# A change to a kernel

A Trainium2 kernel in Tile for eight cores. Each change is traced through the code before it is run; then its result is given, and at the end why.

## The inputs

From the reference program:

~~~python
D_MODEL = 1024
BATCH = 1
SEQ = 2048
DEPTH = 1
GRID_W = 64
CTX_LEN = 256
MIX_W = D_MODEL
HEAD_DIM = 64
GDN_W = MIX_W // 2
HGRN_W = MIX_W - GDN_W
GDN_HEADS = GDN_W // HEAD_DIM
HGRN_HEADS = HGRN_W // HEAD_DIM
CONV_W = 3
CHUNK = 64
D_FF = 4 * D_MODEL
N_MOD = 6
EPS = 1e-6
LB_FLOOR = 1e-30
IN_SIZES = (3 * GDN_W, GDN_W, 4 * GDN_HEADS, HGRN_W, HGRN_W, HGRN_W, HGRN_W, HGRN_W)
N_IN = 4 * GDN_W + 4 * GDN_HEADS + 5 * HGRN_W
kernel_name = 'hybrid_gdn_hgrn2_prefix_dit'
_drawn_inputs = setup_float32
def setup_float32(seed: int = 0) -> dict:
    key = jax.random.key(0)
    ks = jax.random.split(key, 20)
    nrm = lambda k, shape, s: jax.random.normal(k, shape, jnp.float32) * s
    x = nrm(ks[0], (BATCH, SEQ, D_MODEL), 1.0)
    c = nrm(ks[1], (BATCH, D_MODEL), 1.0)
    ctx = nrm(ks[2], (BATCH, CTX_LEN, D_MODEL), 1.0)
    c_ctx = nrm(ks[3], (D_MODEL,), 1.0)
    w_mod = nrm(ks[4], (DEPTH, D_MODEL, N_MOD * D_MODEL), D_MODEL ** -0.5)
    b_mod = nrm(ks[5], (DEPTH, N_MOD * D_MODEL), 0.02)
    norm1_g = 1.0 + nrm(ks[6], (DEPTH, D_MODEL), 0.05)
    norm2_g = 1.0 + nrm(ks[7], (DEPTH, D_MODEL), 0.05)
    w_in = nrm(ks[8], (DEPTH, D_MODEL, N_IN), D_MODEL ** -0.5)
    conv_w = nrm(ks[9], (DEPTH, CONV_W, 3 * GDN_W), CONV_W ** -0.5)
    a_log = jnp.log(jax.random.uniform(ks[10], (DEPTH, 2, GDN_HEADS), jnp.float32, 1.0, 16.0))
    dt_bias = jnp.log(jnp.expm1(jax.random.uniform(ks[11], (DEPTH, 2, GDN_HEADS), jnp.float32, 1e-3, 1e-1)))
    gdn_norm_g = 1.0 + nrm(ks[12], (DEPTH, HEAD_DIM), 0.05)
    hgrn_norm_g = 1.0 + nrm(ks[13], (DEPTH, HEAD_DIM), 0.05)
    lb_logits = nrm(ks[14], (DEPTH, 2, HGRN_W), 0.5)
    w_out = nrm(ks[15], (DEPTH, MIX_W, D_MODEL), MIX_W ** -0.5)
    w_mlp1 = nrm(ks[16], (DEPTH, D_MODEL, D_FF), D_MODEL ** -0.5)
    w_mlp2 = nrm(ks[17], (DEPTH, D_FF, D_MODEL), D_FF ** -0.5)
    final_g = 1.0 + nrm(ks[18], (D_MODEL,), 0.05)
    return {'x': x, 'c': c, 'ctx': ctx, 'c_ctx': c_ctx, 'w_mod': w_mod, 'b_mod': b_mod,
            'norm1_g': norm1_g, 'norm2_g': norm2_g, 'w_in': w_in, 'conv_w': conv_w,
            'a_log': a_log, 'dt_bias': dt_bias, 'gdn_norm_g': gdn_norm_g, 'hgrn_norm_g': hgrn_norm_g,
            'lb_logits': lb_logits, 'w_out': w_out, 'w_mlp1': w_mlp1, 'w_mlp2': w_mlp2, 'final_g': final_g}
def setup_float32(seed=0):
    import zlib
    import numpy as np
    out = dict(_drawn_inputs(seed))
    spreads = {}
    factors = {'ctx': 6.992, 'c_ctx': 5.646, 'gdn_norm_g': 3.738, 'hgrn_norm_g': 4.815}
    for name, (base, spread) in spreads.items():
        noise = np.random.default_rng([zlib.crc32(name.encode()), seed]).standard_normal(out[name].shape)
        drawn = base * np.exp(spread * noise) if base else spread * noise
        out[name] = __import__('jax').numpy.asarray(drawn.astype(out[name].dtype))
    for name, factor in factors.items():
        out[name] = (out[name] * factor).astype(out[name].dtype)
    return out
def setup_inputs():
    return {k: jnp.asarray(v).astype(jnp.bfloat16) for k, v in setup_float32(0).items()}
~~~

## The kernel

This version passes the check below. Parts that the changes do not touch are left out, as marked.

~~~python
import numpy as np
import ml_dtypes
import concourse.bass as bass
from concourse import mybir
F32 = mybir.dt.float32
BF = mybir.dt.bfloat16
U16 = mybir.dt.uint16
AF = mybir.ActivationFunctionType
OP = mybir.AluOpType
PS = bass.MemoryType.PSUM
EPS = 1e-6
ALLG = [list(range(8))]
NCH = 36
C_ID, C_LST, C_INC, C_ALL, C_INCL, C_NEG, C_STR, C_LV, C_HM, C_DIAG, C_DUP, C_ONE = (
    0, 128, 256, 384, 512, 576, 640, 704, 1088, 1472, 1536, 1664)
C_TOT = 1792
def input_shard_spec():
    ax = ("core_a", "core_b", "hbm")
    return {
        "x": (None, ax, None),
        "ctx": (None, ax, None),
    }
def _consts():
    c = np.zeros((128, C_TOT), np.float32)
    i64 = np.arange(64)
    c[:, C_ID:C_ID + 128] = np.eye(128)
    lst_f = (i64[:, None] > i64[None, :]).astype(np.float32)
    inc_f = (i64[:, None] <= i64[None, :]).astype(np.float32)
    c[0:64, C_LST:C_LST + 64] = lst_f
    c[64:128, C_LST + 64:C_LST + 128] = lst_f.T
# ... lines 31 to 37 left out
    c[64:128, C_NEG:C_NEG + 64] = (1 - inc_f.T) * -30000.0
    st_f = (i64[:, None] < i64[None, :]).astype(np.float32)
    c[0:64, C_STR:C_STR + 64] = -st_f
    c[64:128, C_STR:C_STR + 64] = -st_f.T
    j, i = i64[:, None], i64[None, :]
    for l in range(6):
        b = 1 << l
# ... lines 45 to 67 left out
def kernel(tc, ins, outs):
    nc = tc.nc
    out = outs[0]
    V, S, T, G = nc.vector, nc.scalar, nc.tensor, nc.gpsimd
# ... lines 72 to 74 left out
    SW = 4616
    def mm(o, lhsT, rhs, start=True, stop=True):
        return T.matmul(o, lhsT=lhsT, rhs=rhs, start=start, stop=stop, skip_group_check=True)
    def bc(ap, shape):
        return ap.to_broadcast(shape)
# ... lines 80 to 82 left out
    with es:
        cp = es.enter_context(tc.tile_pool(name="cst", bufs=1))
        sp = es.enter_context(tc.tile_pool(name="slots", bufs=1))
        pjp = es.enter_context(tc.tile_pool(name="pj", bufs=2, space=PS))
        pgp = es.enter_context(tc.tile_pool(name="pg", bufs=5, space=PS))
        chp = es.enter_context(tc.tile_pool(name="ch", bufs=1, space=PS))
        pring = chp.tile([128, 8, 64], F32, name="pring")
        def ps(name="ps"):
            return pgp.tile([128, 512], F32, name=name, tag="ps")
        def pj(name="pj"):
            return pjp.tile([128, 512], F32, name=name, tag="pj")
        def slot(i, name):
            return sp.tile([128, SW], BF, name=name, tag=f"s{i}")
        def fview(t):
            return t[:, 0:4608].bitcast(F32)
        xp = es.enter_context(ExitStack())
        P1 = tc.tile_pool(name="p1", bufs=1)
        cst = cp.tile([128, C_TOT], BF, name="cst")
        S.dma_start(out=cst[:], in_=c_dram[:, :])
        ident = cst[:, C_ID:C_ID + 128]
        LST = cst[:, C_LST:C_LST + 128]
        ALLB = cst[:, C_ALL:C_ALL + 128]
        vecs = cp.tile([38, 128], BF, name="vecs")
        modA = cp.tile([128, 8, 4], F32, name="modA")
        modB = cp.tile([128, 8, 4], F32, name="modB")
        moA = cp.tile([128, 4], F32, name="moA")
        moB = cp.tile([128, 4], F32, name="moB")
        mA = modA[:].rearrange("p r t -> p (r t)").rearrange("p (m k s) -> p m k s", m=2, k=8)
        mB = modB[:].rearrange("p r t -> p (r t)").rearrange("p (m k) -> p m k", m=4)
        vcol = cp.tile([128, 38], F32, name="vcol")
        sc = cp.tile([128, 8, 2], BF, name="sc")
        s1 = cp.tile([128, 8, 2], F32, name="s1")
        sh1 = cp.tile([128, 8, 2], BF, name="sh1")
        s2 = cp.tile([128, 8], F32, name="s2")
        cb = cp.tile([128, 10], F32, name="cb")
        ncb = cp.tile([128, 10], F32, name="ncb")
        gn = cp.tile([128, 1], BF, name="gn")
        gnf = cp.tile([128, 1], F32, name="gnf")
        al = cp.tile([128, 2], BF, name="al")
        lnq = cp.tile([128, 1], F32, name="lnq")
        epsc = cp.tile([128, 1], F32, name="epsc")
        cw = cp.tile([3, 192], BF, name="cw")
        cwc = cp.tile([128, 6], F32, name="cwc")
        diag = cp.tile([128, 3, 128], BF, name="diag")
        diagv = cp.tile([64, 3, 64], BF, name="diagv")
        selt = cp.tile([128, 4], F32, name="selt")
        mf = cp.tile([128, 3, 128], F32, name="mf")
        small = cp.tile([128, 16], F32, name="small")
        V.memset(epsc[:], EPS)
        V.memset(lnq[0:64, :], 0.0)
        V.memset(lnq[64:128, :], float(np.log(0.125)))
        p1 = P1.__enter__()
        xTa = p1.tile([128, 8, 1024], BF, name="xTa")
        xTb = p1.tile([128, 8, 1280], BF, name="xTb")
        wl = p1.tile([128, 8, 608], BF, name="wl")
        wc = p1.tile([128, 8, 608], BF, name="wc")
        P0 = tc.tile_pool(name="p0", bufs=1)
        p0 = P0.__enter__()
        win = p0.tile([128, 8, 608], BF, name="win")
        wm = p0.tile([128, 8, 256], BF, name="wm")
        xs = p0.tile([128, 3, 1024], BF, name="xs")
        xTo = [p0.tile([128, 8, n], BF, name=f"xTo{n}") for n in (128, 160)]
        xn = p0.tile([128, 3, 1024], BF, name="xn")
        sy = nc.sync
        xv = ins["x"][0].rearrange("(t p) d -> p t d", p=128)
        sy.dma_start(out=xs[:, 0, :], in_=xv[:, 0])
        for r, ap in ((16, ins["c"][0, :]), (24, ins["c_ctx"][:]), (0, ins["norm1_g"][0, :]), (8, ins["norm2_g"][0, :])):
# ... lines 150 to 159 left out
        for j, off in ((8, 4128), (0, 512), (1, 0), (2, 1024), (3, 1536), (6, 3616), (7, 2080), (4, 2592), (5, 3104)):
            sy.dma_start(out=win[:, :, j * 64:j * 64 + 64], in_=wv[:, :, bass.ds(pid * 64 + off, 64)])
            if j == 8:
                sy.dma_start(out=selt[64:96, :], in_=sel_dram[bass.ds(pid, 1), :, :].rearrange("a r c -> (a r) c"))
                for d in range(2):
                    h = slice(d * 64, d * 64 + 64)
                    sy.dma_start(out=al[h, 0:1], in_=bc(ins["a_log"][0, d:d + 1, bass.ds(pid, 1)], [64, 1]))
                    sy.dma_start(out=al[h, 1:2], in_=bc(ins["dt_bias"][0, d:d + 1, bass.ds(pid, 1)], [64, 1]))
        for a in range(3):
            off = (512, 0, 1024)[a]
            sy.dma_start(out=cw[:, a * 64:a * 64 + 64], in_=ins["conv_w"][0][:, bass.ds(pid * 64 + off, 64)])
        sy.dma_start(out=gn[0:64, :], in_=ins["hgrn_norm_g"][0, :].rearrange("(p o) -> p o", o=1))
        sy.dma_start(out=gn[64:128, :], in_=ins["gdn_norm_g"][0, :].rearrange("(p o) -> p o", o=1))
        def norm_tile(t):
            n = 128 if t < 2 else 32
            junk = p0.tile([128, 1024], BF, name="junk")
            S.activation(junk[0:n, :], xs[0:n, t, :], AF.Square, accum_out=small[0:n, t:t + 1])
            S.activation(small[0:n, 4 + t:5 + t], small[0:n, t:t + 1], AF.Ln, scale=1.0 / 1024, bias=epsc[0:n, :])
            S.activation(small[0:n, 8 + t:9 + t], small[0:n, 4 + t:5 + t], AF.Exp, scale=-0.5)
            V.tensor_scalar(xn[0:n, t, :], xs[0:n, t, :], small[0:n, 8 + t:9 + t], None, op0=OP.mult)
            pt = pgp.tile([128, 8, 128], BF, name="pt", tag="ps")
            for k in range(8):
                T.transpose(pt[:, k, 0:n], xn[0:n, t, k * 128:k * 128 + 128], ident[0:n, 0:n])
            dst = xTo[0][:] if t == 0 else (xTo[1][:, :, 0:128] if t == 1 else xTo[1][:, :, 128:160])
            V.tensor_copy(dst, pt[:, :, 0:n])
        norm_tile(0)
        pv = ps()
        mm(pv[:, 0:38], vecs[:, :], ident[0:38, 0:38])
        V.tensor_copy(vcol[:], pv[:, 0:38])
        cc_ = cp.tile([128, 16], F32, name="cc_")
        S.activation(cc_[:], vcol[:, 16:32], AF.Exp, scale=-1.0)
        V.tensor_scalar(cc_[:], cc_[:], 1.0, None, op0=OP.add)
        V.reciprocal(cc_[:], cc_[:])
        V.tensor_tensor(sc[:].rearrange("p k s -> p s k"), cc_[:].rearrange("p (s k) -> p s k", s=2),
                        vcol[:, 16:32].rearrange("p (s k) -> p s k", s=2), op=OP.mult)
        pm = ps()
# ... lines 196 to 198 left out
        V.tensor_tensor(moA[:].rearrange("p (t s) -> p t s", s=2), pm[:, 0:4].rearrange("p (t s) -> p t s", s=2),
                        bc(vcol[:, 32:34].unsqueeze(2), [128, 2, 2]), op=OP.add)
        norm_tile(1)
        norm_tile(2)
        with tc.collective(replica_groups=ALLG, shared_outs=[xTa[:], modA[:], xTb[:]], sems=3) as cc:
# ... lines 204 to 211 left out
            cc.wait_inc(r2, 16, acquire=[xTb[:]])
        V.scalar_tensor_tensor(s1[:], mA[:, 1], 1.0, bc(vcol[:, 0:8].unsqueeze(2), [128, 8, 2]), op0=OP.add, op1=OP.mult)
        V.tensor_copy(sh1[:], mA[:, 0])
        for c0, c1 in ((512, 608), (0, 128), (128, 256), (256, 512)):
            for k in range(8):
                V.tensor_scalar(wl[:, k, c0:c1], win[:, k, c0:c1], s1[:, k, 0:1], None, op0=OP.mult)
        for k in range(8):
            S.activation(wc[:, k, :], win[:, k, :], AF.Copy, scale=s1[:, k, 1:2])
        pb = ps()
        for ti in range(5):
            m = 128 if ti < 4 else 96
            for k in range(8):
                mm(pb[0:m, ti * 2:ti * 2 + 2], win[:, k, ti * 128:ti * 128 + m], sh1[:, k, :], k == 0, k == 7)
        V.tensor_copy(cb[0:96, 8:10], pb[0:96, 8:10])
        V.tensor_copy(cb[:, 0:8], pb[:, 0:8])
        V.tensor_scalar(ncb[:, 0:8], cb[:, 0:8], -1.0, None, op0=OP.mult)
        P0.__exit__(None, None, None)
        pcw = ps()
        mm(pcw[:, 0:3], cw[:, 0:128], ident[0:3, 0:3])
# ... lines 231 to 233 left out
        for a in range(3):
            G.tensor_scalar(diag[:, a, :], ident, cwc[:, a:a + 1], None, op0=OP.mult)
            G.tensor_scalar(diagv[:, a, :], ident[0:64, 0:64], cwc[0:64, 3 + a:4 + a], None, op0=OP.mult)
        G.tensor_copy(mf[:, 0, :], cst[:, C_INC:C_INC + 128])
        G.tensor_copy(mf[:, 1, :], LST)
        G.tensor_copy(mf[:, 2, :], ALLB)
        G.tensor_copy(gnf[:], gn[:])
        TP = tc.tile_pool(name="tmp", bufs=2, side="right")
        tp = TP.__enter__()
        S0 = slot(0, "abt")
        abt = fview(S0)
        S1, S2, S3, S4, S5, S6, S7, S8, S9 = (slot(i, f"slot{i}") for i in range(1, 10))
        zkq_l, zkq_c = S1[:, 0:2050], S1[:, 2050:2308]
        zv_l, zv_c = S1[0:64, 2308:4358], S1[0:64, 4358:4616]
        kqn = S2[0:64, 0:4608].rearrange("p (n t) -> p n t", t=128)
        kqc, vh = S3[:, 0:2304], S3[:, 2304:4608]
        Ks, q2 = S4[:, 0:2304], S4[:, 2304:4352]
        UN = S5[:, 0:4608].rearrange("p (n t) -> p n t", t=128)
        ch = lambda ap: ap.rearrange("p (n t) -> p n t", t=64)
        kd, CT = ch(S6[:, 0:2304]), ch(S6[:, 2304:4608])
        QKT, PT = ch(S7[:, 0:2048]), ch(S7[:, 2048:4096])
        dec, EG = ch(S8[:, 0:2304]), ch(S8[:, 2304:4352])
        SG, gate = ch(S9[:, 0:2304]), S9[:, 2304:4352]
        for z, n in ((zkq_l, 2050), (zkq_c, 258), (zv_l, 2050), (zv_c, 258)):
            G.memset(z[:, 0:1], 0.0)
            G.memset(z[:, n - 1:n], 0.0)
        xg = (xTa[:].rearrange("p r (k t) -> p r k t", k=8), xTb[:].rearrange("p r (k t) -> p r k t", k=8))
        def tpos(g):
            return 0 if g == 4 else 256 + 512 * g
        def proj_ctx(ti, al_=pj):
            m = 128 if ti < 4 else 96
            p = al_("pjc")
            for k in range(8):
                mm(p[0:m, 0:256], wc[:, k, ti * 128:ti * 128 + m], xg[1][:, :, k, 128:160], k == 0, k == 7)
            return p
        def proj_row(ti, u, i, al_=pj):
            m = 128 if ti < 4 else 96
            p = al_("pjr")
            for k in range(8):
                mm(p[0:m, :], wl[:, k, ti * 128:ti * 128 + m], xg[u][:, 4 * i:4 * i + 4, k, 0:128], k == 0, k == 7)
            return p
        def proj_col(ti, g):
            p = pj("pjq")
            pv_ = p[:].rearrange("p (c r u a) -> p c r u a", c=16, u=2, a=2)
            for u in range(2):
                for k in range(8):
                    rhs = xg[u][:, :, k, 0:128].rearrange("p r (a c) -> p c r a", c=64)[:, 16 * g:16 * g + 16]
                    mm(pv_[:, :, :, u, :], wl[:, k, ti * 128:ti * 128 + 128], rhs, k == 0, k == 7)
            return p
        def rowdst(ap, u, i):
            return ap.rearrange("p (r u t) -> p r u t", u=2, t=128)[:, 4 * i:4 * i + 4, u, :]
        def rt(ap):
            return ap.rearrange("p (r t) -> p r t", t=128)
        ROW = ((0, 0), (0, 1), (1, 0), (1, 1))
        GR = (4, 0, 1, 2, 3)
        MS = tc.manual_schedule(engines={mybir.EngineType.Activation})
        MS.__enter__()
        for u, i in ROW:
            p = proj_row(4, u, i, ps)
            V.tensor_scalar(rowdst(abt[64:96, 256:2304], u, i), rt(p[64:96, :]), cb[64:96, 8:9], None, op0=OP.add)
            S.activation(rowdst(gate[0:64, :], u, i), rt(p[0:64, :]), AF.Identity, bias=cb[0:64, 8:9])
        p = proj_ctx(4, ps)
        V.tensor_scalar(abt[64:96, 0:256], p[64:96, 0:256], cb[64:96, 9:10], None, op0=OP.add)
        pg = ps()
        pgv = pg[:, 0:72].rearrange("p (n a) -> p n a", a=2)
        for n in range(NCH):
            for d in range(2):
                mm(pgv[d * 64:d * 64 + 64, n, :], abt[64:96, n * 64:n * 64 + 64], selt[64:96, 2 * d:2 * d + 2])
        g2 = cp.tile([128, 2, NCH], F32, name="g2")
        g2t = cp.tile([128, 2, NCH], F32, name="g2t")
        logg = cp.tile([128, NCH], F32, name="logg")
        beta = cp.tile([128, NCH], F32, name="beta")
        alf = cp.tile([128, 2], F32, name="alf")
        e3 = cp.tile([128, 3, NCH], F32, name="e3")
        neg = cp.tile([128, NCH], F32, name="neg")
        gst = cp.tile([128, NCH], F32, name="gst")
        V.tensor_copy(alf[:], al[:])
        V.tensor_scalar(g2[:, 0, :], pgv[:, :, 0], alf[:, 1:2], None, op0=OP.add)
        V.tensor_scalar(g2[:, 1, :], pgv[:, :, 1], -1.0, None, op0=OP.mult)
        V.scalar_tensor_tensor(g2t[:], g2[:], -1.0, g2[:], op0=OP.mult, op1=OP.max)
        S.activation(g2t[:], g2t[:], AF.Exp, scale=-1.0)
        S.activation(g2t[:], g2t[:], AF.Ln, bias=1.0)
        V.scalar_tensor_tensor(g2[:], g2[:], 0.0, g2t[:], op0=OP.max, op1=OP.add)
        S.activation(alf[:, 0:1], alf[:, 0:1], AF.Exp)
        V.tensor_scalar(logg[:], g2[:, 0, :], alf[:, 0:1], -1.0, op0=OP.mult, op1=OP.mult)
        S.activation(beta[:], g2[:, 1, :], AF.Exp, scale=-1.0)
        p3 = ps()
        for a in range(3):
            mm(p3[:, a * NCH:a * NCH + NCH], mf[:, a, :], logg[:])
        S.activation(e3[:], p3[:, 0:3 * NCH].rearrange("p (a n) -> p a n", a=3), AF.Exp)
        V.tensor_scalar(neg[:], e3[:, 0, :], -1.0, None, op0=OP.mult)
        def steporder(dst, src):
            V.tensor_copy(dst[0:64, :], src[0:64, :])
            V.tensor_copy(dst[64:128, 0:4], src[64:128, 0:4][:, ::-1])
            V.tensor_copy(dst[64:128, 4:NCH], src[64:128, 4:NCH][:, ::-1])
        steporder(gst, e3[:, 2, :])
        i64 = ident[0:64, 0:64]
        j64 = ident[64:128, 64:128]
        halves = (slice(0, 64), slice(64, 128))
        BATCH = ((0, 4), (4, 12), (28, 36), (12, 20), (20, 28))
        def c3(ap, nb):
            return ap.rearrange("p (n t) -> p n t", n=nb)
        def fl(ap):
            return ap.rearrange("p n t -> p (n t)")
        for u, i in ROW:
            p = proj_row(0, u, i, ps)
            V.tensor_scalar(rowdst(zkq_l[:, 1:2049], u, i), rt(p[:]), cb[:, 0:1], None, op0=OP.add)
        p = proj_ctx(0, ps)
        V.tensor_scalar(zkq_c[:, 1:257], p[:, 0:256], cb[:, 1:2], None, op0=OP.add)
        for c0, c1 in BATCH:
            nb = c1 - c0
            w = nb * 64
            Gt = tp.tile([128, 512], BF, name="Gt")
            G.tensor_tensor(c3(Gt[:, 0:w], nb), bc(cst[:, C_INCL:C_INCL + 64].unsqueeze(1), [128, nb, 64]),
                            bc(logg[:, c0:c1].unsqueeze(2), [128, nb, 64]), op=OP.mult)
            p = ps("dd")
            mm(p[:, 0:w], LST, Gt[:, 0:w], True, False)
            mm(p[:, 0:w], ident, bc(cst[:, C_NEG:C_NEG + 64].unsqueeze(1), [128, nb, 64]), False, True)
            S.activation(fl(dec[:, c0:c1, :]), p[:, 0:w], AF.Exp)
            if c0:
                pe = ps("eg")
                mm(pe[:, 0:w], ALLB, Gt[:, 0:w])
                S.activation(fl(EG[:, c0 - 4:c1 - 4, :]), pe[:, 0:w], AF.Exp)
        for g in GR:
            z, o, n = (zkq_c, 0, 256) if g == 4 else (zkq_l, 512 * g, 512)
            p = ps("cv")
            for a in range(3):
                mm(p[:, 0:n], diag[:, a, :], z[:, o + a:o + a + n], a == 0, a == 2)
            sl = slice(tpos(g), tpos(g) + n)
            S.activation(kqc[:, sl], p[:, 0:n], AF.Silu)
        for g in GR:
            n = 256 if g == 4 else 512
            sl = slice(tpos(g), tpos(g) + n)
            sq = tp.tile([128, 512], BF, name="sq")
            G.tensor_tensor(sq[:, 0:n], kqc[:, sl], kqc[:, sl], op=OP.mult)
            p = ps("nr")
            mm(p[:, 0:n], ALLB, sq[:, 0:n])
            rsf = tp.tile([128, 512], F32, name="rsf")
            S.activation(rsf[:, 0:n], p[:, 0:n], AF.Ln, bias=epsc[:])
            rs = tp.tile([128, 512], BF, name="rs")
            S.activation(rs[:, 0:n], rsf[:, 0:n], AF.Exp, scale=-0.5, bias=lnq[:])
            c0, c1 = tpos(g) // 64, (tpos(g) + n) // 64
            for h, o in ((0, 0), (64, 64)):
                V.tensor_tensor(kqn[:, c0:c1, o:o + 64], ch(kqc[h:h + 64, sl]), ch(rs[h:h + 64, 0:n]), op=OP.mult)
        F = fview(slot(0, "F"))
        def p_thread():
            for u, i in ROW:
                p = proj_row(1, u, i)
                V.tensor_scalar(rowdst(zv_l[:, 1:2049], u, i), rt(p[0:64, :]), cb[0:64, 2:3], None, op0=OP.add)
                S.activation(rowdst(gate[64:128, :], u, i), rt(p[64:128, :]), AF.Silu, bias=cb[64:128, 2:3])
                yield
            p = proj_ctx(1)
            V.tensor_scalar(zv_c[:, 1:257], p[0:64, 0:256], cb[0:64, 3:4], None, op0=OP.add)
            yield
            for g in GR:
                z, o, n = (zv_c, 0, 256) if g == 4 else (zv_l, 512 * g, 512)
                p = pj("cv")
                for a in range(3):
                    mm(p[0:64, 0:n], diagv[:, a, :], z[:, o + a:o + a + n], a == 0, a == 2)
                S.activation(vh[0:64, tpos(g):tpos(g) + n], p[0:64, 0:n], AF.Silu)
                if g != 4:
                    yield
            for g in GR:
                p, n = (proj_ctx(3), 256) if g == 4 else (proj_col(3, g), 512)
                b = 6 + (g == 4)
                V.tensor_scalar(vh[64:128, tpos(g):tpos(g) + n], p[0:64, 0:n], cb[0:64, b:b + 1], 0.125,
                                op0=OP.add, op1=OP.mult)
                if g < 4:
                    gs = slice(g * 512, g * 512 + 512)
                    S.activation(q2[0:64, gs], p[64:128, :], AF.Silu, bias=cb[64:128, b:b + 1])
                    G.tensor_copy(q2[64:128, gs], q2[0:64, gs])
                yield
            for g in GR:
                p, n = (proj_ctx(2), 256) if g == 4 else (proj_col(2, g), 512)
                b = 4 + (g == 4)
                sl = slice(tpos(g), tpos(g) + n)
                S.activation(F[:, sl], p[:, 0:n], AF.Sigmoid, bias=cb[:, b:b + 1])
                S.activation(Ks[:, sl], p[:, 0:n], AF.Sigmoid, bias=ncb[:, b:b + 1], scale=-1.0)
                G.tensor_scalar(F[:, sl], F[:, sl], 1e-30, None, op0=OP.add)
                yield
            S.activation(gate[0:64, :], gate[0:64, :], AF.Sigmoid)
        def eo(ap, b, t_):
            return ap.rearrange("p (a t b) -> p a t b", t=2, b=b)[:, :, t_, :]
        def gdn_batch(c0, c1):
# ... lines 418 to 421 left out
            col = lambda ap: bc(ap.unsqueeze(2), [128, nb, 64])
            sn = [slice(n * 64, n * 64 + 64) for n in range(nb)]
            Bm = tp.tile([128, 512], BF, name="Bm", bufs=3)
            G.tensor_tensor(c3(Bm[:, 0:w], nb), bcc(cst[:, C_STR:C_STR + 64]), col(beta[:, c0:c1]), op=OP.mult)
# ... lines 426 to 430 left out
            N = tp.tile([128, 512], BF, name="N", bufs=5)
            V.tensor_tensor(N[:, 0:w], pk[:, 0:w], Bm[:, 0:w], op=OP.mult)
            def level_mask(l, eng):
                Nl = tp.tile([128, 512], BF, name="Nl", bufs=6)
                eng.tensor_tensor(c3(Nl[:, 0:w], nb), c3(N[:, 0:w], nb),
                                  bcc(cst[:, C_LV + 64 * l:C_LV + 64 * l + 64]), op=OP.mult)
                return Nl
            N0 = level_mask(0, V)
            yield
            At = tp.tile([128, 512], BF, name="At", bufs=5)
            Bt = tp.tile([128, 512], BF, name="Bt", bufs=5)
# ... lines 442 to 455 left out
            for l in range(1, 6):
# ... lines 457 to 461 left out
                Yt = tp.tile([128, 512], BF, name="Yt", bufs=5)
# ... lines 463 to 467 left out
                for n in range(nb):
                    s_ = sn[n]
                    c_ = slice(n * 32, n * 32 + 32)
                    d_ = slice(256 + n * 32, 256 + n * 32 + 32)
                    if l < 5:
                        mm(pab[0:64, c_], Bt[0:64, s_], eo(Yt[0:64, s_], b, 0))
                    mm(pab[64:128, c_], Yt[64:128, s_], eo(At[64:128, s_], b, 0))
                    mm(pab[0:64, d_], Yt[0:64, s_], eo(Bt[0:64, s_], b, 1))
                    if l < 5:
                        mm(pab[64:128, d_], At[64:128, s_], eo(Yt[64:128, s_], b, 1))
                ha = slice(0, 128) if l < 5 else slice(64, 128)
                hb_ = slice(0, 128) if l < 5 else slice(0, 64)
                Ae = eo(At[ha, 0:w], b, 0)
                V.tensor_tensor(Ae, Ae, pab[ha, 0:w // 2].rearrange("p (a b) -> p a b", b=b), op=OP.add)
                Bo = eo(Bt[hb_, 0:w], b, 1)
                V.tensor_tensor(Bo, Bo, pab[hb_, 256:256 + w // 2].rearrange("p (a b) -> p a b", b=b), op=OP.add)
                if l == 1 and lat:
                    pq = ps("kq")
# ... lines 486 to 493 left out
                if l == 3:
# ... lines 495 to 498 left out
                    kT = tp.tile([128, 512], BF, name="kT")
# ... lines 500 to 510 left out
            for q_ in range(0, nb, 4):
                pu = ps("uw")
                for n in range(q_, q_ + 4):
                    o_ = slice((n - q_) * 128, (n - q_) * 128 + 128)
                    mm(pu[0:64, o_], Bt[0:64, sn[n]], UN[0:64, c0 + n, :])
                    mm(pu[64:128, o_], At[64:128, sn[n]], UN[64:128, c0 + n, :])
# ... lines 517 to 535 left out
        def gstep(t):
            pc = pring[:, t % 8, :]
            for h, n in ((halves[0], fwd[t]), (halves[1], bwd[t])):
                mm(pc[h, :], kd[h, n, :], UN[h, n, 0:64], True, False)
                mm(pc[h, :], CT[h, n, :], SG[h, t, :], False, True)
            V.scalar_tensor_tensor(SG[:, t + 1, :], SG[:, t, :], gst[:, t:t + 1], pc[:], op0=OP.mult, op1=OP.add)
        H = {}
        def h_thread():
            yield from pt_
            P1.__exit__(None, None, None)
            H["pool"] = tc.tile_pool(name="hp", bufs=1)
            H["hp"] = hp = H["pool"].__enter__()
            X = hp.tile([128, NCH, 64], BF, name="X")
            Y = hp.tile([128, NCH, 64], BF, name="Y")
            A = hp.tile([128, 16, 64], BF, name="A")
            kst = hp.tile([128, NCH, 64], BF, name="kst")
            hvT = hp.tile([128, NCH, 64], BF, name="hvT")
            tots = [F] + [hp.tile([128, 1152 >> l], F32, name=f"tot{l}")[:] for l in range(6)]
            Kc, Fc, qc = ch(Ks), ch(F), ch(q2)
            wm1 = hp.tile([128, 8, 512], BF, name="wm1")
            sy.dma_start(out=wm1[:], in_=wmv[:, :, bass.ds(pid * 512 + 2048, 512)])
            pm = ps()
            for t in range(4):
                for k in range(8):
                    mm(pm[:, t:t + 1], wm1[:, k, t * 128:t * 128 + 128], sc[:, k, 0:1], k == 0, k == 7)
            V.tensor_tensor(moB[:], pm[:, 0:4], vcol[:, 34:38], op=OP.add)
            def hgrn_half(c0, c1):
                L0 = max(c0, 4)
# ... lines 564 to 571 left out
                V.tensor_copy(Y[0:64, c0:c1], Kc[0:64, c0:c1])
                p = pj("dg")
                for m in range(npair):
                    for par in range(2):
# ... lines 576 to 580 left out
                for l in range(6):
                    b = 1 << l
                    p, pq_ = pj("hf"), ps("hb")
                    for n in range(L0, c1):
                        m, par = (n - L0) // 2, (n - L0) % 2
# ... lines 586 to 604 left out
            def hgrn_kv(c0, c1):
                pk, pv2 = pj("tk"), pj("tv")
                w = (c1 - c0) * 64
                for n in range(c0, c1):
                    s_ = slice((n - c0) * 64, (n - c0) * 64 + 64)
                    mm(pk[0:64, s_], Y[0:64, n, :], i64)
                    mm(pk[64:128, s_], X[64:128, n, :], j64)
                    for h in halves:
                        mm(pv2[h, s_], vh[64:128, n * 64:n * 64 + 64], j64)
                S.activation(fl(kst[:, c0:c1, :]), pk[:, 0:w], AF.Copy)
                S.activation(fl(hvT[:, c0:c1, :]), pv2[:, 0:w], AF.Copy)
            yield from rr([hgrn_half(0, 20), hgrn_half(20, 36)])
            QP = hp.tile([128, 32, 64], BF, name="QP")
# ... lines 618 to 622 left out
            fst = hp.tile([128, NCH], F32, name="fst")
            fst1 = hp.tile([128, NCH], F32, name="fst1")
# ... lines 625 to 629 left out
            for t0 in range(0, NCH - 1, 8):
                yield
                p = pj("hc")
                nt = min(8, NCH - 1 - t0)
                for t in range(t0, t0 + nt):
                    s_ = slice((t - t0) * 64, (t - t0) * 64 + 64)
                    for h, n in ((halves[0], fwd[t]), (halves[1], bwd[t])):
                        mm(p[h, s_], kst[h, n, :], hvT[h, n, :])
                S.activation(Cc[:, :, t0 + 1:t0 + 1 + nt], p[:, 0:nt * 64].rearrange("p (t v) -> p v t", v=64), AF.Copy)
            SH = hp.tile([128, 64, NCH], BF, name="SH")
            D0 = fview(slot(4, "D0"))
            G.tensor_copy(D0.rearrange("p (v t) -> p v t", t=NCH), bc(fst[:].unsqueeze(1), [128, 64, NCH]))
            V.tensor_tensor_scan(SH[:].rearrange("p v t -> p (v t)"), D0, Cc.rearrange("p v t -> p (v t)"), 0.0,
                                 op0=OP.mult, op1=OP.add)
            SHc = hp.tile([128, 64, 32], BF, name="SHc")
            S.activation(SHc[0:64, :, :], SH[0:64, :, 4:NCH], AF.Copy)
            V.tensor_copy(SHc[64:128, :, :], SH[64:128, :, 4:NCH][:, :, ::-1])
            H.update(SHc=SHc, QP=QP, hvT=hvT, A=A)
        def rr(gens):
            gens = list(gens)
            while gens:
                for g_ in list(gens):
                    try:
                        next(g_)
                    except StopIteration:
                        gens.remove(g_)
                yield
        def chain_thread(ts):
            with tc.high_priority():
                for t in ts:
                    gstep(t)
            return
            yield
# ... lines 663 to 665 left out
        def vready(c1):
            pass
        def gmain():
            yield from rr([gdn_batch(*BATCH[i]) for i in (0, 1, 2)])
            with tc.high_priority():
                for t in range(12):
                    gstep(t)
            yield from rr([gdn_batch(*BATCH[i]) for i in (3, 4)])
            TP.__exit__(None, None, None)
            for t in range(12, NCH - 1):
                with tc.high_priority():
                    gstep(t)
                if t % 3 == 2:
                    yield
        for _ in rr([ht, gmain()]):
            pass
        hp = H["hp"]
        SHc, QP, hvT, A = H["SHc"], H["QP"], H["hvT"], H["A"]
        SGc = hp.tile([128, 32, 64], BF, name="SGc")
        for a in range(4):
            t0 = 4 + 8 * a
            S.activation(SGc[0:64, 8 * a:8 * a + 8, :], SG[0:64, t0:t0 + 8, :], AF.Copy)
            G.tensor_copy(SGc[64:128, 24 - 8 * a:32 - 8 * a, :], SG[64:128, t0:t0 + 8, :][:, ::-1, :])
        wp = es.enter_context(tc.tile_pool(name="wp", bufs=1, side="right"))
        wout = wp.tile([128, 8, 1024], BF, name="wout", tag="wout")
        wo = ins["w_out"][0]
        sy.dma_start(out=wout[0:64, :, :], in_=wo[512:1024, :].rearrange("(r p) d -> p r d", p=64))
        sy.dma_start(out=wout[64:128, :, :], in_=wo[0:512, :].rearrange("(r p) d -> p r d", p=64))
        xr = wp.tile([128, 2, 1024], BF, name="xr")
        sy.dma_start(out=xr[:], in_=xv)
        fgb = wp.tile([128, 1024], BF, name="fgb")
        sy.dma_start(out=fgb[:], in_=bc(ins["final_g"][:].rearrange("(o d) -> o d", o=1), [128, 1024]))
        yall = wp.tile([128, 8, 256], BF, name="yall")
        yst = hp.tile([128, 2048], BF, name="yst")
        for g in range(4):
            po = ps("po")
            for i in range(8):
                s_ = slice(i * 64, i * 64 + 64)
                n = 8 * g + i
                mm(po[64:128, s_], UN[:, n + 4, 0:64], QKT[:, n, :], True, False)
                mm(po[64:128, s_], SGc[:, n, :], PT[:, n, :], False, True)
                nh = 16 * (g // 2) + 2 * i + (g % 2)
                h = halves[g % 2]
                mm(po[0:64, s_], hvT[h, nh + 4, :], A[h, nh // 2, :], True, False)
                mm(po[0:64, s_], SHc[:, :, nh], QP[:, nh, :], False, True)
            sq = hp.tile([128, 512], BF, name="osq", bufs=2)
            S.activation(sq[:], po[:], AF.Square)
            pn = ps("on")
            mm(pn[:], ALLB, sq[:])
            rs = hp.tile([128, 512], F32, name="ors", bufs=2)
            S.activation(rs[:], pn[:], AF.Ln, scale=1.0 / 64, bias=epsc[:])
            S.activation(rs[:], rs[:], AF.Exp, scale=-0.5)
            y1 = hp.tile([128, 512], BF, name="y1", bufs=2)
            V.scalar_tensor_tensor(y1[:], po[:], gnf[:], rs[:], op0=OP.mult, op1=OP.mult)
            gs = slice(g * 512, g * 512 + 512)
            V.tensor_tensor(yst[64:128, gs], y1[64:128, :], gate[64:128, gs], op=OP.mult)
            hv_ = lambda t_: (t_[0:64, :].rearrange("p (r c) -> p c r", c=64)[:, 32 * (g // 2):32 * (g // 2) + 32, :]
                              .rearrange("p (i g2 e) r -> p i g2 e r", g2=2, e=2)[:, :, g % 2])
            V.tensor_tensor(hv_(yst), y1[0:64, :].rearrange("p (i e r) -> p i e r", i=8, e=2), hv_(gate), op=OP.mult)
        MS.__exit__(None, None, None)
        with tc.collective(replica_groups=ALLG, shared_outs=[modB[:], yall[:]], sems=2) as cc:
            rm, r0 = cc.sems
            cc.remote_dma_broadcast_einops(modB[:], moB[:], remote_sem=rm, repeat="R p f -> S p R f")
            cc.remote_dma_broadcast_einops(yall[:], yst[:].rearrange("p (s f) -> p s f", s=8), remote_sem=r0,
                                           rearrange="R p S f -> S p R f")
            cc.wait_inc(rm, 16, acquire=[modB[:]])
            cc.wait_inc(r0, 16, acquire=[yall[:]])
        w1v = ins["w_mlp1"][0].rearrange("(k p) f -> p k f", p=128)
        w2v = ins["w_mlp2"][0].rearrange("(f p) d -> p f d", p=128)
        H["pool"].__exit__(None, None, None)
        w1t, w2t = [], []
        for j, s in enumerate((1, 8, 2, 3, 4, 0, 6, 5)):
            w = slot(s, f"w1_{j}")[:, 0:4096].rearrange("p (k f) -> p k f", k=8)
            sy.dma_start(out=w, in_=w1v[:, :, j * 512:j * 512 + 512])
            w1t.append(w)
        m1 = es.enter_context(tc.tile_pool(name="m1", bufs=2, side="right"))
        lp = es.enter_context(tc.tile_pool(name="lp", bufs=1))
        for j in range(8):
            if j < 2:
                w = slot((7, 9)[j], f"w2_{j}")[:, 0:4096].rearrange("p (f d) -> p f d", f=4)
            else:
                w = lp.tile([128, 4, 1024], BF, name=f"w2_{j}")[:]
            sy.dma_start(out=w, in_=w2v[:, j * 4:j * 4 + 4, :])
            w2t.append(w)
        V.scalar_tensor_tensor(s2[:], mB[:, 2], 1.0, vcol[:, 8:16], op0=OP.add, op1=OP.mult)
        ones = cst[:, C_ONE:C_ONE + 128]
        mbc = []
        for m in (0, 3):
            t_ = wp.tile([128, 1024], BF, name=f"mbc{m}")
            for hf in range(2):
                p = ps("mb")
                for k in range(4):
                    dgm = m1.tile([128, 128], BF, name="dgm")
                    V.tensor_scalar(dgm[:], ident, mB[:, m, hf * 4 + k:hf * 4 + k + 1], None, op0=OP.mult)
                    mm(p[:, k * 128:k * 128 + 128], ones, dgm[:])
                S.activation(t_[:, hf * 512:hf * 512 + 512], p[:], AF.Copy)
            mbc.append(t_)
        x1 = m1.tile([128, 2, 1024], F32, name="x1", bufs=1)
        h2n = m1.tile([128, 2, 1024], BF, name="h2n", bufs=1)
        h2T = m1.tile([128, 8, 256], BF, name="h2T", bufs=1)
        sm2 = m1.tile([128, 16], F32, name="sm2", bufs=1)
        def rstd(src, i):
            junk = m1.tile([128, 1024], BF, name="junk", bufs=1)
            S.activation(junk[:], src, AF.Square, accum_out=sm2[:, i:i + 1])
            S.activation(sm2[:, i + 4:i + 5], sm2[:, i:i + 1], AF.Ln, scale=1.0 / 1024, bias=epsc[:])
            S.activation(sm2[:, i + 8:i + 9], sm2[:, i + 4:i + 5], AF.Exp, scale=-0.5)
            return sm2[:, i + 8:i + 9]
        for tt in range(2):
            for hf in range(2):
                p = ps("wo")
                fs = slice(hf * 512, hf * 512 + 512)
                for r in range(8):
                    mm(p[:], yall[:, r, tt * 128:tt * 128 + 128], wout[:, r, fs], r == 0, r == 7)
                V.tensor_tensor(x1[:, tt, fs], p[:], mbc[0][:, fs], op=OP.mult)
                V.tensor_tensor(x1[:, tt, fs], x1[:, tt, fs], xr[:, tt, fs], op=OP.add)
            r_ = rstd(x1[:, tt, :], tt)
            V.tensor_scalar(h2n[:, tt, :], x1[:, tt, :], r_, None, op0=OP.mult)
            pt = pgp.tile([128, 8, 128], BF, name="pt", tag="ps")
            for k in range(8):
                T.transpose(pt[:, k, :], h2n[:, tt, k * 128:k * 128 + 128], ident)
            for k in range(8):
                dst = h2T[:, k, tt * 128:tt * 128 + 128]
                if k % 2:
                    S.activation(dst, pt[:, k, :], AF.Identity, scale=s2[:, k:k + 1], bias=mB[:, 1, k:k + 1])
                else:
                    V.tensor_scalar(dst, pt[:, k, :], s2[:, k:k + 1], mB[:, 1, k:k + 1], op0=OP.mult, op1=OP.add)
        hT = wp.tile([128, 32, 256], BF, name="hT", tag="wout")
        for f2 in range(16):
            p = pj("m1")
            for e in range(2):
                f = f2 * 2 + e
# ... lines 797 to 799 left out
            rl = m1.tile([128, 512], BF, name="rl")
            S.activation(rl[:], p[:], AF.Relu)
            V.tensor_tensor(hT[:, 2 * f2:2 * f2 + 2, :].rearrange("p a t -> p (a t)"), rl[:], rl[:], op=OP.mult)
        ost = m1.tile([128, 2, 1024], BF, name="ost", bufs=1)
        ov = out[0].rearrange("(r t p) d -> t p r d", t=2, p=128)
        for tt in range(2):
# ... lines 806 to 810 left out
            for hf in range(2):
                fs = slice(hf * 512, hf * 512 + 512)
                tmp = m1.tile([128, 512], F32, name="tmpz")
                V.tensor_tensor(tmp[:], pz[hf][:], mbc[1][:, fs], op=OP.mult)
                V.tensor_tensor(x1[:, tt, fs], x1[:, tt, fs], tmp[:], op=OP.add)
            r_ = rstd(x1[:, tt, :], 2 + tt)
            oal = [slot(s, f"oall{tt}{s}")[:, 0:4096].rearrange("p (r d) -> p r d", r=8)
                   for s in ((0, 1), (2, 3))[tt]]
            for hf in range(2):
                fs = slice(hf * 512, hf * 512 + 512)
                V.scalar_tensor_tensor(ost[:, tt, fs], x1[:, tt, fs], r_, fgb[:, fs], op0=OP.mult, op1=OP.mult)
            with tc.collective(replica_groups=ALLG, shared_outs=oal, sems=2) as cc:
# ... lines 823 to 830 left out
~~~

## The check

Each version is built for the chip and then run in the instruction-level simulator with its race detector on. The run must end, and the outputs must be finite and agree with the reference within bounds. A version can fail by a data race, a semaphore race, a deadlock, NaN or inf, wrong values, a read of memory that it has not written, or a refusal by the build. The simulator fills memory that was never written with NaN and refuses most reads of bytes that still belong to an earlier tile. Tile gives a tile its slot at its first write; tiles of one tag take their slots in the order in which the code first writes them, while other ready work may be reordered; a deadlock over slots is found when the kernel is built.

## Change 1, to the kernel above

~~~diff
--- before.py
+++ after.py
@@ -121,6 +121,7 @@
         al = cp.tile([128, 2], BF, name="al")
         lnq = cp.tile([128, 1], F32, name="lnq")
         epsc = cp.tile([128, 1], F32, name="epsc")
+        mhalf = cp.tile([128, 1], F32, name="mhalf")
         cw = cp.tile([3, 192], BF, name="cw")
         cwc = cp.tile([128, 6], F32, name="cwc")
         diag = cp.tile([128, 3, 128], BF, name="diag")
@@ -129,6 +130,7 @@
         mf = cp.tile([128, 3, 128], F32, name="mf")
         small = cp.tile([128, 16], F32, name="small")
         V.memset(epsc[:], EPS)
+        V.memset(mhalf[:], -0.5)
         V.memset(lnq[0:64, :], 0.0)
         V.memset(lnq[64:128, :], float(np.log(0.125)))
         p1 = P1.__enter__()
@@ -174,8 +176,8 @@
             n = 128 if t < 2 else 32
             junk = p0.tile([128, 1024], BF, name="junk")
             S.activation(junk[0:n, :], xs[0:n, t, :], AF.Square, accum_out=small[0:n, t:t + 1])
-            S.activation(small[0:n, 4 + t:5 + t], small[0:n, t:t + 1], AF.Ln, scale=1.0 / 1024, bias=epsc[0:n, :])
-            S.activation(small[0:n, 8 + t:9 + t], small[0:n, 4 + t:5 + t], AF.Exp, scale=-0.5)
+            G.tensor_scalar(small[0:n, 4 + t:5 + t], small[0:n, t:t + 1], 1.0 / 1024, EPS, op0=OP.mult, op1=OP.add)
+            G.tensor_tensor(small[0:n, 8 + t:9 + t], small[0:n, 4 + t:5 + t], mhalf[0:n, :], op=OP.pow)
             V.tensor_scalar(xn[0:n, t, :], xs[0:n, t, :], small[0:n, 8 + t:9 + t], None, op0=OP.mult)
             pt = pgp.tile([128, 8, 128], BF, name="pt", tag="ps")
             for k in range(8):
@@ -294,6 +296,11 @@
             S.activation(rowdst(gate[0:64, :], u, i), rt(p[0:64, :]), AF.Identity, bias=cb[0:64, 8:9])
         p = proj_ctx(4, ps)
         V.tensor_scalar(abt[64:96, 0:256], p[64:96, 0:256], cb[64:96, 9:10], None, op0=OP.add)
+        for u, i in ROW:
+            p = proj_row(0, u, i, ps)
+            V.tensor_scalar(rowdst(zkq_l[:, 1:2049], u, i), rt(p[:]), cb[:, 0:1], None, op0=OP.add)
+        p = proj_ctx(0, ps)
+        V.tensor_scalar(zkq_c[:, 1:257], p[:, 0:256], cb[:, 1:2], None, op0=OP.add)
         pg = ps()
         pgv = pg[:, 0:72].rearrange("p (n a) -> p n a", a=2)
         for n in range(NCH):
@@ -335,11 +342,6 @@
             return ap.rearrange("p (n t) -> p n t", n=nb)
         def fl(ap):
             return ap.rearrange("p n t -> p (n t)")
-        for u, i in ROW:
-            p = proj_row(0, u, i, ps)
-            V.tensor_scalar(rowdst(zkq_l[:, 1:2049], u, i), rt(p[:]), cb[:, 0:1], None, op0=OP.add)
-        p = proj_ctx(0, ps)
-        V.tensor_scalar(zkq_c[:, 1:257], p[:, 0:256], cb[:, 1:2], None, op0=OP.add)
         for c0, c1 in BATCH:
             nb = c1 - c0
             w = nb * 64
@@ -361,6 +363,7 @@
                 mm(p[:, 0:n], diag[:, a, :], z[:, o + a:o + a + n], a == 0, a == 2)
             sl = slice(tpos(g), tpos(g) + n)
             S.activation(kqc[:, sl], p[:, 0:n], AF.Silu)
+        rsf = {}
         for g in GR:
             n = 256 if g == 4 else 512
             sl = slice(tpos(g), tpos(g) + n)
@@ -368,10 +371,13 @@
             G.tensor_tensor(sq[:, 0:n], kqc[:, sl], kqc[:, sl], op=OP.mult)
             p = ps("nr")
             mm(p[:, 0:n], ALLB, sq[:, 0:n])
-            rsf = tp.tile([128, 512], F32, name="rsf")
-            S.activation(rsf[:, 0:n], p[:, 0:n], AF.Ln, bias=epsc[:])
+            rsf[g] = tp.tile([128, 512], F32, name="rsf", bufs=5)
+            S.activation(rsf[g][:, 0:n], p[:, 0:n], AF.Ln, bias=epsc[:])
+        for g in GR:
+            n = 256 if g == 4 else 512
+            sl = slice(tpos(g), tpos(g) + n)
             rs = tp.tile([128, 512], BF, name="rs")
-            S.activation(rs[:, 0:n], rsf[:, 0:n], AF.Exp, scale=-0.5, bias=lnq[:])
+            S.activation(rs[:, 0:n], rsf[g][:, 0:n], AF.Exp, scale=-0.5, bias=lnq[:])
             c0, c1 = tpos(g) // 64, (tpos(g) + n) // 64
             for h, o in ((0, 0), (64, 64)):
                 V.tensor_tensor(kqn[:, c0:c1, o:o + 64], ch(kqc[h:h + 64, sl]), ch(rs[h:h + 64, 0:n]), op=OP.mult)
@@ -697,6 +703,7 @@
         sy.dma_start(out=fgb[:], in_=bc(ins["final_g"][:].rearrange("(o d) -> o d", o=1), [128, 1024]))
         yall = wp.tile([128, 8, 256], BF, name="yall")
         yst = hp.tile([128, 2048], BF, name="yst")
+        ors = []
         for g in range(4):
             po = ps("po")
             for i in range(8):
@@ -712,11 +719,16 @@
             S.activation(sq[:], po[:], AF.Square)
             pn = ps("on")
             mm(pn[:], ALLB, sq[:])
-            rs = hp.tile([128, 512], F32, name="ors", bufs=2)
+            rs = hp.tile([128, 512], F32, name="ors", bufs=4)
             S.activation(rs[:], pn[:], AF.Ln, scale=1.0 / 64, bias=epsc[:])
+            osb = hp.tile([128, 512], F32, name="osb", bufs=4)
+            V.tensor_scalar(osb[:], po[:], gnf[:], None, op0=OP.mult)
+            ors.append((rs, osb))
+        for g in range(4):
+            rs, osb = ors[g]
             S.activation(rs[:], rs[:], AF.Exp, scale=-0.5)
             y1 = hp.tile([128, 512], BF, name="y1", bufs=2)
-            V.scalar_tensor_tensor(y1[:], po[:], gnf[:], rs[:], op0=OP.mult, op1=OP.mult)
+            V.tensor_tensor(y1[:], osb[:], rs[:], op=OP.mult)
             gs = slice(g * 512, g * 512 + 512)
             V.tensor_tensor(yst[64:128, gs], y1[64:128, :], gate[64:128, gs], op=OP.mult)
             hv_ = lambda t_: (t_[0:64, :].rearrange("p (r c) -> p c r", c=64)[:, 32 * (g // 2):32 * (g // 2) + 32, :]
@@ -767,8 +779,8 @@
         def rstd(src, i):
             junk = m1.tile([128, 1024], BF, name="junk", bufs=1)
             S.activation(junk[:], src, AF.Square, accum_out=sm2[:, i:i + 1])
-            S.activation(sm2[:, i + 4:i + 5], sm2[:, i:i + 1], AF.Ln, scale=1.0 / 1024, bias=epsc[:])
-            S.activation(sm2[:, i + 8:i + 9], sm2[:, i + 4:i + 5], AF.Exp, scale=-0.5)
+            G.tensor_scalar(sm2[:, i + 4:i + 5], sm2[:, i:i + 1], 1.0 / 1024, EPS, op0=OP.mult, op1=OP.add)
+            G.tensor_tensor(sm2[:, i + 8:i + 9], sm2[:, i + 4:i + 5], mhalf[:], op=OP.pow)
             return sm2[:, i + 8:i + 9]
         for tt in range(2):
             for hf in range(2):
~~~

### Trace

1. The hunks, in the diff's order.
 - `mhalf` [128,1] F32 joins pool `cst`, with a VectorE memset to -0.5.
 - `norm_tile` computes rstd with GpSimd mult/add then pow, on `small` columns t, 4+t, 8+t.
 - The five `proj_row(0)`/`proj_ctx(0)` evacuations into `zkq_l`/`zkq_c` move ahead of `pg`; PSUM tag `ps`.
 - `rsf` becomes a dict of five tiles, bufs 2 to 5, and the loop splits into Ln then Exp.
 - The output loop splits: `ors` bufs 2 to 4, new `osb` F32 bufs 4, and `y1` built from `osb`.
 - `rstd` uses GpSimd pow on `sm2`.

2. Is `mhalf` written before it is read, over every partition? `V.memset(mhalf[:], -0.5)` fills 128 partitions. It precedes `norm_tile(0)` in the text, so Tile records a read after write. The readers take `mhalf[0:n, :]` with n = 128, 128, 32, and `mhalf[:]` in `rstd`. Pool `cst` stays open to the end, so `rstd` still finds the tile.

3. Are the GpSimd operands legal? `small`, `sm2` and `mhalf` are all SBUF F32; none lies in PSUM, which the Trainium skill (PSUM page) denies to GpSimd. Both tensors in the pow are [n,1] and start at partition 0. Whether pow is accepted by GpSimd's `tensor_tensor` is something the Trainium skill does not say, so a small doubt remains.
 The value is (sum/1024 + 1e-6) ** -0.5, the same quantity as exp(-0.5·ln(sum/1024 + eps)). The base is at least 1e-6, so no NaN arises.

4. Is the chain ordered? ACT writes column t through `accum_out`; GpSimd reads it and writes 4+t; GpSimd reads that and writes 8+t; VectorE reads 8+t as its pointer scalar. The Trainium skill (GPSIMD page) warns that consecutive Pool instructions are no barrier between Q7 cores. Here each partition reads only its own column, hence its own core's bytes, and Tile tracks the dependence besides. For t = 2 only rows 0:32 are written and read. In `rstd`, i runs 0 to 3 and columns reach 11 of 16. No gap appears.

5. Does the moved `zkq` block meet its names and bytes? `rowdst`, `rt`, `ROW`, `cb`, `wl`, `wc` are defined above it. Edges come from `G.memset(z[:, 0:1], 0.0)` and `G.memset(z[:, n - 1:n], 0.0)`, also above. For ROW (0,0), `rowdst` takes rows 0 to 3 of u=0; for (1,1), rows 4 to 7 of u=1; together with (0,1) and (1,0) all 16 blocks of 128 fill columns 1:2049. `zkq_c[:, 1:257]` fills the rest. The conv reading offsets o+a to o+a+n comes later. No intervening line writes S1, and `cb` does not change between old and new place.

6. Can the PSUM order stick? Tag `ps` has five slots. In code order: five `abt` tiles, five `zkq` tiles, `pg`, `p3`, then dd/eg. The first `zkq` tile needs the readers of some `abt` tile, the VectorE add and, for a `proj_row` tile, ACT Identity; ACT has no earlier manual work waiting on `zkq`. Then `pg` needs a `zkq` evacuation by VectorE, whose inputs are just the matmul and `cb`. No cycle.

7. The split at `rsf`: does the ACT manual order trap a slot? ACT order becomes Ln for g = 4,0,1,2,3, then Exp for 4,0,1,2,3. Five `rsf` tiles are live at once and there are five slots, so the fifth Ln does not wait for an Exp. With the old count of two this would have stuck; `bufs=5` closes it. PSUM "nr" tiles are released by each Ln. `rs` keeps two slots: the third Exp waits for the first VectorE products, which read `rs` and `kqc` only. `n` and `sl` are recomputed in the second loop, and for g = 4 both loops use 0:256, so nothing unwritten is read.

8. The output loop: the first loop's ACT order is Square0, Ln0, up to Square3, Ln3; then Exp0 to Exp3. Four `ors` and four `osb` slots match four live tiles. `po` was held until `y1`; now `osb` releases it. Each pass takes two `ps` tiles. At g = 2 `po` and `pn` are tiles five and six; six waits for an earlier one, such as `po` 0, released by Square0 and the VectorE mult, neither of which waits on Exp. ACT's Square and VectorE's mult both read the same `po` bank; the language tracker serialises two engines in one bank of a tensor. `gnf` is F32 [128,1], written by GpSimd earlier.
 Values: (po·gnf)·rs equals the old product; F32 `osb` adds no rounding to bf16. `rs, osb = ors[g]` pairs by g, and `hv_` is called inside its own pass.

9. Space, first the `tmp` stage. `cst` with 32-byte padding is about 9760 bytes, slots 10 × 9248 = 92480, `p1` 16384 + 20480 + 9728 + 9728 = 56320: together 158560. Printed `tmp` tags: Gt 2048, sq 2048, rsf 10240, rs 2048, Bm 3072, N 5120, Nl 6144, At, Bt, Yt 15360, kT 2048 = 48128. The sum is 206688 of about 208 KiB. Left-out lines of `gdn_batch` may hold further tags, so the full total cannot be formed.

10. Output stage: `hp` printed tags: X, Y, kst, hvT 18432, A 2048, tots 9072, wm1 8192, QP 4096, fst and fst1 320, SH 4608, SHc 4096, SGc 4096, yst 4096, osq 2048, ors 8192, osb 8192, y1 2048 = 79536. `wp` by then: wout 16384, xr 4096, fgb 2048, yall 4096 = 26624. With 9760 + 92480 this is 208400, or 212496 counting the two later `mbc` tiles. Both lie under about 212,800, the latter by about 300 bytes. `h_thread` is partly left out, so another `hp` tile could exceed it.
 Is `hp` charged alongside `tmp`? `TP.__exit__` comes before `osb` in the text and tiles take slots at first write, so `osb` need not fit beside `tmp`. A pool reserved whole from its opening would give 9760 + 92480 + 79536 + 48128 = 229904, too much; no printed line shows such reservation.

11. The late stage: lp 49152, wp 30720, m1 29248 with 102240 gives 211360. Only the 32 bytes of `mhalf` are new, and this still fits.

12. Weighing: dependencies, slot counts and values all close. The riskiest new access is the second loop's read of `rsf[g]`, closed by `bufs=5`; its counterpart for `ors`/`osb` is closed by `bufs=4`. The open doubts are SBUF space in the `hp` stage and GpSimd pow, both of which would be build refusals. The forecast is a pass, with a build refusal as the alternative.

Verdict before the run: it passes the check (chance of passing: 71 in 100).

### Result

The version was refused by the build.

~~~text
ValueError: Not enough space for pool "hp" with 77.6875 kb per partition, max_allocated=0 in MemoryType.SB. There was 61 kb per partition left
Pool allocated at kernel.py:613
~~~

## Trying a fix

The message refuses pool `hp`: 77.6875 kb, 79552 bytes, against 61 kb left. With 32-byte rounding, the printed `hp` tiles sum to exactly 79552, `ors` and `osb` included, so the pool is reserved whole when `h_thread` opens it. `TP.__exit__` comes later, in `gmain`, so 48128 printed bytes of `tmp` still stand beside it. The diff added 12288 bytes to `hp` and 6144 to `tmp`. The reservation that step 10 set aside is the fault. With `tmp` as it stands beside it, `hp` must stay within 62464 bytes; the repair keeps all live buffers. Moving only `ors` and `osb` leaves 63168, so `osq` and `y1` move too. A pool opened beside `wp`, after `tmp` closes, supplies this; it must close before `m1` and `lp` open.

~~~diff
--- before.py
+++ after.py
@@ -705,34 +705,35 @@
         yst = hp.tile([128, 2048], BF, name="yst")
         ors = []
-        for g in range(4):
-            po = ps("po")
-            for i in range(8):
-                s_ = slice(i * 64, i * 64 + 64)
-                n = 8 * g + i
-                mm(po[64:128, s_], UN[:, n + 4, 0:64], QKT[:, n, :], True, False)
-                mm(po[64:128, s_], SGc[:, n, :], PT[:, n, :], False, True)
-                nh = 16 * (g // 2) + 2 * i + (g % 2)
-                h = halves[g % 2]
-                mm(po[0:64, s_], hvT[h, nh + 4, :], A[h, nh // 2, :], True, False)
-                mm(po[0:64, s_], SHc[:, :, nh], QP[:, nh, :], False, True)
-            sq = hp.tile([128, 512], BF, name="osq", bufs=2)
-            S.activation(sq[:], po[:], AF.Square)
-            pn = ps("on")
-            mm(pn[:], ALLB, sq[:])
-            rs = hp.tile([128, 512], F32, name="ors", bufs=4)
-            S.activation(rs[:], pn[:], AF.Ln, scale=1.0 / 64, bias=epsc[:])
-            osb = hp.tile([128, 512], F32, name="osb", bufs=4)
-            V.tensor_scalar(osb[:], po[:], gnf[:], None, op0=OP.mult)
-            ors.append((rs, osb))
-        for g in range(4):
-            rs, osb = ors[g]
-            S.activation(rs[:], rs[:], AF.Exp, scale=-0.5)
-            y1 = hp.tile([128, 512], BF, name="y1", bufs=2)
-            V.tensor_tensor(y1[:], osb[:], rs[:], op=OP.mult)
-            gs = slice(g * 512, g * 512 + 512)
-            V.tensor_tensor(yst[64:128, gs], y1[64:128, :], gate[64:128, gs], op=OP.mult)
-            hv_ = lambda t_: (t_[0:64, :].rearrange("p (r c) -> p c r", c=64)[:, 32 * (g // 2):32 * (g // 2) + 32, :]
-                              .rearrange("p (i g2 e) r -> p i g2 e r", g2=2, e=2)[:, :, g % 2])
-            V.tensor_tensor(hv_(yst), y1[0:64, :].rearrange("p (i e r) -> p i e r", i=8, e=2), hv_(gate), op=OP.mult)
+        with tc.tile_pool(name="oq", bufs=2, side="right") as oq:
+            for g in range(4):
+                po = ps("po")
+                for i in range(8):
+                    s_ = slice(i * 64, i * 64 + 64)
+                    n = 8 * g + i
+                    mm(po[64:128, s_], UN[:, n + 4, 0:64], QKT[:, n, :], True, False)
+                    mm(po[64:128, s_], SGc[:, n, :], PT[:, n, :], False, True)
+                    nh = 16 * (g // 2) + 2 * i + (g % 2)
+                    h = halves[g % 2]
+                    mm(po[0:64, s_], hvT[h, nh + 4, :], A[h, nh // 2, :], True, False)
+                    mm(po[0:64, s_], SHc[:, :, nh], QP[:, nh, :], False, True)
+                sq = oq.tile([128, 512], BF, name="osq", bufs=2)
+                S.activation(sq[:], po[:], AF.Square)
+                pn = ps("on")
+                mm(pn[:], ALLB, sq[:])
+                rs = oq.tile([128, 512], F32, name="ors", bufs=4)
+                S.activation(rs[:], pn[:], AF.Ln, scale=1.0 / 64, bias=epsc[:])
+                osb = oq.tile([128, 512], F32, name="osb", bufs=4)
+                V.tensor_scalar(osb[:], po[:], gnf[:], None, op0=OP.mult)
+                ors.append((rs, osb))
+            for g in range(4):
+                rs, osb = ors[g]
+                S.activation(rs[:], rs[:], AF.Exp, scale=-0.5)
+                y1 = oq.tile([128, 512], BF, name="y1", bufs=2)
+                V.tensor_tensor(y1[:], osb[:], rs[:], op=OP.mult)
+                gs = slice(g * 512, g * 512 + 512)
+                V.tensor_tensor(yst[64:128, gs], y1[64:128, :], gate[64:128, gs], op=OP.mult)
+                hv_ = lambda t_: (t_[0:64, :].rearrange("p (r c) -> p c r", c=64)[:, 32 * (g // 2):32 * (g // 2) + 32, :]
+                                  .rearrange("p (i g2 e) r -> p i g2 e r", g2=2, e=2)[:, :, g % 2])
+                V.tensor_tensor(hv_(yst), y1[0:64, :].rearrange("p (i e r) -> p i e r", i=8, e=2), hv_(gate), op=OP.mult)
         MS.__exit__(None, None, None)
         with tc.collective(replica_groups=ALLG, shared_outs=[modB[:], yall[:]], sems=2) as cc:
~~~

`hp` falls to 59072 bytes, under 62464. Once `tmp` closes, 110592 bytes are open to `hp`, `wp` and `oq`, which take 59072 + 30720 + 20480 = 110272. That leaves only 320 bytes, and less if the 61 kb is rounded. The right-side order is `wp`, `oq`, then `m1` after the `with` ends. Slot counts stay as traced. GpSimd `pow` remains the main fault that this refusal may hide. Chance of passing: 77 in 100.

The patched version passed the check.

The pass confirms that `hp` fits once the output tiles leave it, and that GpSimd `pow` builds and gives right values here; it was not run on a chip. The patch cures the fault for the check and keeps both `bufs` raises and `osb`. The try takes the 61 kb as exact and so counts 320 bytes free at the output stage, or fewer. No run tested each hunk alone.

## Why change 1 failed

The deciding rule, shown by the message, is that a pool takes its whole size when it is opened, beside every pool still open. Before the change that sum, over the printed tiles, was 9728 + 92480 + 41984 + 67264 = 211456, which fitted in about 212,800 by about 1,300. The growth in `tmp` and `hp`, with 32 bytes for `mhalf`, took it to 229920. How many times each thread yields before `hp` opens cannot be counted from the printed lines alone. The 61 kb settles that `tmp` was still open: without it about 108 kb would have been left.

On a chip. The build refuses this version, so no program exists and nothing reaches a chip.

The trace in hindsight. Step 10 went wrong. It formed the failing sum, 229904, then set it aside: "tiles take slots at first write, so `osb` need not fit beside `tmp`". First write decides when a tile gets a slot within its pool. It does not decide when the pool's own bytes are claimed, and that was assumed without a check.

The printed `TP.__exit__` stands in `gmain` after batches 3 and 4, while `hp` opens in `h_thread`, run beside it by `rr([ht, gmain()])`. That `TP.__exit__` precedes `osb` in the text is therefore beside the point; what matters is whether it precedes the opening of `hp`. The `bufs` changes in both pools called for the sum at that opening.

The step's 79536 also misses 16 bytes of padding on the 144-byte `tot`; the corrected total is 229920. Its output-stage sum becomes 212512, which still fits by about 300.

To carry over. When a change raises `bufs` or adds a tile in a pool, add up the full sizes of all pools open together, both when that pool is entered and at each opening of another pool while it is open. Include those that another interleaved thread closes only later, and do not count a pool's tiles from their first writes.
